# A change to a kernel

A Trainium2 kernel in raw Bass. Each change is traced through the code before it is run; then its result is given, and at the end why.

## The inputs

From the reference program:

~~~python
D_MODEL = 1024
BATCH = 1
SEQ = 256
DEPTH = 2
CHUNK = 64
Q_BLOCK = 128
HEAD_DIM = 64
N_HEADS_DIFF = 4
N_HEADS_SB = 4
N_HEADS_FOX = 4
DIFF_VDIM = 2 * HEAD_DIM
WIDTH_DIFF = N_HEADS_DIFF * DIFF_VDIM
WIDTH_SB = N_HEADS_SB * HEAD_DIM
WIDTH_FOX = N_HEADS_FOX * HEAD_DIM
N_BRANCH = 3
ROPE_THETA = 10000.0
N_EXPERTS = 8
TOP_K = 2
D_FF = 3584
ALPHA = (2 * DEPTH) ** 0.25
BETA = (8 * DEPTH) ** -0.25
N_DENSE = (DEPTH + 1) // 2
N_MOE = DEPTH // 2
SPLIT_SIZES = (
    N_HEADS_DIFF * 2 * HEAD_DIM,
    N_HEADS_DIFF * 2 * HEAD_DIM,
    WIDTH_DIFF,
    WIDTH_SB, WIDTH_SB, WIDTH_SB,
    WIDTH_FOX, WIDTH_FOX, WIDTH_FOX,
    N_HEADS_FOX,
    N_BRANCH * D_MODEL,
)
N_IN = sum(SPLIT_SIZES)
kernel_name = "hybrid_diff_stickbreak_fox_moe_deepnorm"
~~~

The reference program's inputs, by name, type and shape:

~~~text
x: float32 [1, 256, 1024]
ln_in_g: float32 [1024]
ln_in_b: float32 [1024]
w_in: float32 [2, 1024, 6148]
b_forget: float32 [2, 4]
lam_q1: float32 [2, 64]
lam_k1: float32 [2, 64]
lam_q2: float32 [2, 64]
lam_k2: float32 [2, 64]
diff_norm_g: float32 [2, 128]
w_up_diff: float32 [2, 512, 1024]
w_up_sb: float32 [2, 256, 1024]
w_up_fox: float32 [2, 256, 1024]
w_out: float32 [2, 1024, 1024]
ln_mix_g: float32 [2, 1024]
ln_mix_b: float32 [2, 1024]
ln_ffn_g: float32 [2, 1024]
ln_ffn_b: float32 [2, 1024]
w_gate_dense: float32 [1, 1024, 3584]
w_up_dense: float32 [1, 1024, 3584]
w_down_dense: float32 [1, 3584, 1024]
w_router: float32 [1, 1024, 8]
b_router: float32 [1, 8]
w_gate_moe: float32 [1, 8, 1024, 3584]
w_up_moe: float32 [1, 8, 1024, 3584]
w_down_moe: float32 [1, 8, 3584, 1024]
~~~

## The kernel

This version passes the check below. Parts that the changes do not touch are left out, as marked.

~~~python
import math
from collections import namedtuple
from contextlib import ExitStack
import numpy as np
import concourse.bass as bass
from concourse import mybir
F32 = mybir.dt.float32
F32R = mybir.dt.float32r
I32 = mybir.dt.int32
ALU = mybir.AluOpType
ACT = mybir.ActivationFunctionType
AX = mybir.AxisListType.X
P = 128
D = 1024
SEQ = 256
DEPTH = 2
TILES = SEQ // P
KT = D // P
CHUNK = 64
HD = 64
N_EXP = 8
D_FF = 3584
FC = D_FF // 512
# ... lines 24 to 29 stand in the diff
MIX_BASE = [0, MIX_UNITS + ITEM_UNITS]
DENSE_BASE = MIX_UNITS
MOE_BASE = 2 * MIX_UNITS + ITEM_UNITS
U_F, U_GATE, U_UP, U_OUT = 12, 14, 26, 32
SLOTS_A, SLOTS = 7, 16
FIRST_SLOTS = (10, 11, 2, 3, 4, 5, 8, 9, 12, 13, 16, 17, 20, 21, 6, 7, 0, 1, 14, 15, 18, 19)
IN_CAT, IN_UPPER, IN_ACT = 20, 21, 18
RING = tuple(slot for slot in FIRST_SLOTS if slot < SLOTS)
LOOP_SLOTS = 14
HRING, MOE_HRING = 4, 3
KIND = "SSBSSBSS"
POS_RANK = [0, 7, 1, 6, 5, 2, 4, 3]
FIRST_EXPERT = N_EXP - 1
CAP = {"B": 128, "S": 64}
SEQUENCE = [(kind, position) for position, kind in enumerate(KIND)]
STATIC_ITEMS = len(SEQUENCE) - 1
ITEM_AT = [MOE_BASE + ITEM_UNITS * i for i in range(len(SEQUENCE))]
LOOP_BASE = ITEM_AT[STATIC_ITEMS]
LEVELS = 3
OVER, PLACES = 5, LEVELS * N_EXP
POSITIONS = 8 + OVER
Groups = namedtuple("Groups", "width units gate up down")
WHOLE = Groups([1024, 1024, 1024, 512], [4, 4, 4, 2], [0, 8, 20, 32], [4, 12, 24, 34], [16, 28, 36, 40])
SMALL_MIX = 1920
RT = 824
GROUPS = [("diff", 1), ("sb", 1), ("fox", 1), ("diff", 0), ("sb", 0), ("fox", 0)]
BANK = [2, 2, 4, 2, 4, 2]
Q_BLK = {"diff": 0, "sb": 8, "fox": 12}
K_BLK = {"diff": 4, "sb": 10, "fox": 14}
CAT_OFF = {"diff": 0, "sb": 512, "fox": 768}
FREED_BY = [0, 1, 1, 2, 3, 4]
ROUNDS_BEFORE = [0, 2, 4, 6, 7, 8]
ROUNDS = 9
JOB = [(0, 0, 2), (0, 1, 3), (1, 0, 4), (1, 1, 5)]
HEADS_JOB = [(1, 0, 4), (1, 1, 5), (0, 0, 2), (0, 1, 4)]
MERGED_JOB = [(0, 0, 6), (1, 0, 7), (0, 1, 4), (1, 1, 5)]
LATE_JOB = [(0, 0, 4), (0, 1, 5), (1, 0, 6), (1, 1, 7)]
SCATTER_BANKS = (4, 5, 6, 7)
COLS = {}
N_CONST = 0
# ... lines 70 to 76 stand in the diff
def mix_words(k):
    if U_F <= k < U_GATE:
        return 4 * NF
    return 1024 if U_UP <= k < U_OUT and (k - U_UP) % 3 else 2048
def constants():
    c = np.zeros((P, N_CONST), np.float32)
    def put(name, value):
        a, b = COLS[name]
        c[:, a:b] = np.broadcast_to(value, (P, b - a))
    p = np.arange(P)
    s = np.arange(SEQ)
    put("ident", np.eye(P))
    put("tri", np.concatenate([(p[:, None] + P * k <= s[None, :]) for k in range(TILES)], 1))
    put("iota", p[None, :] + 1)
    put("iota64", p[None, :] % 64 + 1)
    put("iota8", np.arange(N_EXP)[None, :])
    put("lower", np.tril(np.ones((N_EXP, N_EXP)), -1).reshape(1, -1))
    put("tie", np.array([1e6 if e == FIRST_EXPERT else 7.0 - e for e in range(N_EXP)])[None, :])
    put("posrank", np.array(POS_RANK)[None, :])
    put("caps", np.array([CAP[k] + CAP["S"] * i for i in range(LEVELS) for k in KIND])[None, :])
    put("overj", np.arange(OVER)[None, :])
    q, k = p[:, None] + P, np.arange(SEQ)[None, :]
    put("mfox", np.where(k <= q, 0.0, NEG))
    put("mdiff", np.where(k // CHUNK <= q // CHUNK, 0.0, NEG))
    put("msb", np.where(k < q, 0.0, NEG))
    half = HD // 2
    inv = (np.float32(10000.0) ** (-np.arange(half, dtype=np.float32) / np.float32(half))).astype(np.float32)
    ang = (s.astype(np.float32)[:, None] * inv[None, :]).astype(np.float32)
# ... lines 105 to 111 stand in the diff
    def put(k, w, r0, r1, c0, c1):
        part = w[:, r0:r1, c0:c1].reshape(DEPTH, -1, P, c1 - c0).transpose(0, 2, 1, 3)
        stream[:, k, :, 0:mix_words(k)] = part.reshape(DEPTH, P, -1)
    for hk in range(2):
        r = 512 * hk
        for cc in range(6):
            put(2 * cc + hk, w_in, r, r + 512, 512 * cc, 512 * cc + 512)
            put(U_GATE + 2 * cc + hk, w_in, r, r + 512, QKV + NF + 512 * cc, QKV + NF + 512 * cc + 512)
        put(U_F + hk, w_in, r, r + 512, QKV, QKV + NF)
        for cc in range(2):
            put(U_OUT + 2 * hk + cc, w_out, r, r + 512, 512 * cc, 512 * cc + 512)
    for cc in range(2):
        for b, w in enumerate((w_up_diff, w_up_sb, w_up_fox)):
            put(U_UP + 3 * cc + b, w, 0, w.shape[1], 512 * cc, 512 * cc + 512)
    return stream
def item_stream(w_gate, w_up, w_down):
    n = w_gate.shape[0]
    stream = np.empty((n, ITEM_UNITS, P, 2048), w_gate.dtype)
    for f in range(FC):
        k = 6 * f - 2 if f else 0
        for j, w in enumerate((w_gate, w_up)):
            part = w[0, :, 512 * f:512 * f + 512].reshape(2, 4, P, 512).transpose(0, 2, 1, 3)
            stream[0, k + 2 * j:k + 2 * j + 2] = part.reshape(2, P, 2048)
        k = 6 * f + 8 if f < FC - 1 else ITEM_UNITS - 2
        part = w_down[0, 512 * f:512 * f + 512, :].reshape(2, 2, P, D).transpose(0, 2, 1, 3)
        stream[0, k:k + 2] = part.reshape(2, P, 2048)
    w0 = 0
    for g in range(4):
        width, units = WHOLE.width[g], WHOLE.units[g]
        for k, w in ((WHOLE.gate[g], w_gate), (WHOLE.up[g], w_up)):
            part = w[1:, :, w0:w0 + width].reshape(n - 1, units, KT // units, P, width)
# ... lines 143 to 182 left out
def build(nc, x, consts, ln_in, w_mix, b_forget, lam_qk, diff_g,
          ln_mix, ln_ffn, w_router, b_router, w_item, out):
    with ExitStack() as ctx:
        cursor = [18 * 1024]
        def at(name, shape, dt, offset):
            return nc.alloc_sbuf_tensor_at(name, shape, dt, offset=offset)
        def size(shape):
            return (int(np.prod(shape[1:])) * 4 + 31) // 32 * 32
        def place(name, shape, dt=F32):
            offset = cursor[0]
            cursor[0] += size(shape)
            return at(name, shape, dt, offset)
        top = 229344 // 64 * 64
        ring_b_at = top - (SLOTS - SLOTS_A - 1) * 8192
        def place_in_b(slot):
            return 14 - slot + 2 * (slot % 2)
        def ring_at(slot):
            return ring_a_at + slot * 8192 if slot <= SLOTS_A else ring_b_at + place_in_b(slot) * 8192
        ring_a_at = cursor[0]
        cursor[0] += SLOTS_A * 8192
        raw_a = at("raw_a", [P, SLOTS_A + 1, 2048], F32, ring_a_at)
        lo_a = at("lo_a", [P, SLOTS_A + 1, 2048], F32R, ring_a_at)
        w_hi_at = cursor[0]
        w_hi = place("w_hi", [P, HRING, 2048], F32R)
        h = place("h", [P, TILES, D])
        act_at = cursor[0]
        act_hi = place("act_hi", [P, KT, SEQ], F32R)
        act_lo = place("act_lo", [P, KT, SEQ], F32R)
        cat_at = cursor[0]
        cat = place("cat", [P, TILES, D])
        small = place("small", [P, 64])
        f_hi = place("f_hi", [P, 2, 4 * NF], F32R)
# ... lines 215 to 220 stand in the diff
        prob_even = place("prob_even", [P, 2048])
        prob_odd = place("prob_odd", [P, 1024])
        gates_at = top - 56 * 1024
        assert cursor[0] <= gates_at, cursor[0]
        cursor[0] = gates_at
        gates = place("gates", [P, TILES, 3, D])
        sb_tmp = place("sb_tmp", [P, 1024])
        wT = place("wT", [P, 2, 4, P])
        v_sb = place("v_sb", [P, TILES, D])
        qkT_at = cursor[0]
        qkT = place("qkT", [P, 16, SEQ])
        assert cursor[0] <= top, cursor[0]
        q_stage = at("q_stage", [P, 2, TILES, 512], F32, p_at)
        ln_gb = at("ln_gb", [P, 2, D], F32, p_at)
        hd_hi = at("hd_hi", [P, KT, SEQ], F32R, qkT_at)
        hd_lo = at("hd_lo", [P, KT, SEQ], F32R, qkT_at + KT * SEQ * 4)
        cursor[0] = gates_at
        d_sig = place("d_sig", [P, TILES, 512])
        d_hid = place("d_hid", [P, TILES, 512])
        dhid_hi = place("dhid_hi", [P, 2, TILES, 4, P], F32R)
        dhid_lo = place("dhid_lo", [P, 2, TILES, 4, P], F32R)
        assert cursor[0] <= gates_at + TILES * 3 * D * 4
        ln_gb_last = at("ln_gb_last", [P, 2, D], F32, ring_at(LAST_PARAMS))
        raw_x = at("raw_x", [P, 2, 2048], F32, w_hi_at + 2 * 8192)
        raw_upper = at("raw_upper", [P, 2048], F32, w_hi_at + 8192)
        raw_cat = at("raw_cat", [P, 2048], F32, cat_at)
        raw_act = at("raw_act", [P, 2, 2048], F32, act_at)
        raw_b = at("raw_b", [P, SLOTS - SLOTS_A - 1, 2048], F32, ring_b_at)
        lo_b = at("lo_b", [P, SLOTS - SLOTS_A - 1, 2048], F32R, ring_b_at)
        x_rt = at("x_rt", [P, KT, SEQ], F32, act_at)
        cursor[0] = act_at
# ... lines 252 to 255 left out
        cursor[0] = shared_at
        rt = place("rt", [P, RT])
        sig_at = cursor[0]
        sig = place("sig", [P, 1024])
        hid_at = cursor[0]
        hid = place("hid", [P, 1024])
        d_at = cursor[0]
        d_hi = place("d_hi", [P, D], F32R)
        d_lo = at("d_lo", [P, D], F32R, hid_at)
        d_end = at("d_end", [P, D], F32, d_at)
        hidT = at("hidT", [P, 6, P], F32, d_at)
        prod = at("prod", [P, 512], F32, sig_at + 512 * 4)
        scat = place("scat", [P, TILES, P], F32R)
        gath = place("gath", [P, TILES, P])
        x_small = at("x_small", [P, KT, 64], F32, cst_at + COLS["tri"][0] * 4)
        assert cursor[0] <= ring_b_at, (cursor[0], ring_b_at)
# ... lines 272 to 282 left out
        def raw_pair(slot):
            if slot >= SLOTS:
                return (raw_act if slot == IN_ACT else raw_x).rearrange("p a n -> p (a n)")
            both = raw_a[:, slot:slot + 2, :] if slot <= SLOTS_A else raw_b[:, place_in_b(slot):place_in_b(slot) + 2, :]
            return both.rearrange("p a n -> p (a n)")
        def w_lo(slot):
            return lo_a[:, slot, :] if slot <= SLOTS_A else lo_b[:, place_in_b(slot), :]
        def w_upper(g):
            return f_hi[:, F_PART[g], :] if g in F_PART else w_hi[:, HI_SLOT[g], :]
        def c(name):
            a, b = COLS[name]
            return cst[:, a:b]
        ident = c("ident")
        iota = c("iota")
        tri = c("tri").rearrange("p (k s) -> p k s", k=TILES)
        used, used_mix = [0], [0]
        sq = sb_tmp[:, 0:512]
        def scratch(n):
            a = used_mix[0]
            used_mix[0] += n
            return small_mix[:, a:a + n]
        def kept(n):
            a = used[0]
            used[0] += n
            return small[:, a:a + n]
        lamq = scratch(DEPTH * 4 * HD).rearrange("p (l m d) -> p l m d", l=DEPTH, m=4)
        diffg = scratch(P)
        bfc = scratch(DEPTH)[0:NF, :]
        diffg2 = scratch(DEPTH * P).rearrange("p (l f) -> p l f", l=DEPTH)
        lam_s = scratch(2)
        lam_e = scratch(2)
        lam = scratch(1)
# ... lines 315 to 321 stand in the diff
        rsum = scratch(8)
        f_row = scratch(SEQ)[0:NF, :]
        assert used_mix[0] <= SMALL_MIX, used_mix[0]
        b_rt = kept(N_EXP)
        mv = kept(TILES * 2).rearrange("p (t m) -> p t m", t=TILES)
        bst = kept(TILES * 12).rearrange("p (t c m) -> p t c m", t=TILES, c=2)
        rv = kept(4)
        idle = kept(1)
        rr = kept(4)
        rn = kept(4)
        half_sums = kept(TILES * 2)
        minus_mean = kept(TILES)
        spread = kept(TILES)
        tiny = kept(1)
        assert used[0] <= 64, used[0]
        rused = [0]
        def route(n):
            a = rused[0]
            rused[0] += n
            return rt[:, a:a + n]
        def by_tile(n):
            return route(TILES * n).rearrange("p (t e) -> p t e", t=TILES)
        logits = by_tile(N_EXP)
        sel = by_tile(N_EXP)
        oh1 = by_tile(N_EXP)
        oh2 = by_tile(N_EXP)
        ahead = by_tile(N_EXP)
        dd = by_tile(1)
        ee = by_tile(1)
        w1 = by_tile(1)
        w2 = by_tile(1)
# ... lines 353 to 374 left out
        def sem(name):
            return ctx.enter_context(nc.semaphore(name))
        s_raw = [sem(f"raw_loaded_{s}") for s in range(SLOTS_A)]
        s_pair = [sem(f"pair_loaded_{s}") for s in range(SLOTS // 2 + 2)]
        s_in_cat = sem("unit_in_cat_loaded")
        s_in_upper = sem("unit_in_upper_loaded")
        s_last = [sem(f"block_{j}_of_last_unit_loaded") for j in range(2)]
        s_hi = sem("hi_split")
        s_lo = sem("lo_split")
        s_used = sem("unit_used")
        s_cst = sem("const_loaded")
        s_par = sem("params_loaded")
        s_x = [sem(f"x_loaded_{t}") for t in range(TILES)]
        s_id = sem("ident_loaded")
        s_gbf = sem("first_ln_params_loaded")
        s_gb = sem("ln_params_loaded")
        s_gbl = sem("last_ln_params_loaded")
        s_lnd = sem("ln_params_used")
        s_h = sem("h_ready")
        s_tp = sem("transposed")
        s_tph = sem("transposed_hi")
        s_tpl = sem("transposed_lo")
        s_y = sem("first_tile_summed")
        s_rv = sem("variance_ready")
        s_rr = sem("root_ready")
        s_mn = sem("mean_ready")
        s_sq = sem("squares_summed")
        s_idle = sem("one_ready")
        s_lam = sem("lambda_sums")
        s_lame = sem("lambda_exps")
        s_rope = sem("rope_done")
        s_qev = sem("qkv_copied")
        s_qt = sem("qk_transposed")
        s_qte = sem("qk_copied")
        s_fx = sem("forget_logit")
# ... lines 410 to 415 stand in the diff
        s_sbl = sem("sb_log_done")
        s_ei = sem("exp_input")
        s_ex = sem("exp_done")
        s_w = sem("weights_ready")
        s_wt = sem("weights_transposed")
        s_wte = sem("weights_copied")
        s_pv = sem("pv_done")
        s_pve = sem("pv_copied")
        s_rms = sem("rms_done")
        s_gl = sem("gate_logits_copied")
        s_sg = sem("gates_done")
        s_gm = sem("branches_gated")
        s_pch = sem("first_branches_added")
        s_half = sem("first_branches_of_right_half_added")
        s_mrg = sem("merged")
        s_dsig = sem("dense_sigmoid")
        s_dgs = sem("dense_silu")
        s_dhd = sem("dense_hidden")
        s_dtr = sem("dense_hidden_transposed")
        s_dth = sem("dense_hidden_hi")
        s_dtl = sem("dense_hidden_lo")
        s_rta = sem("router_tokens_copied_left")
        s_rtv = sem("router_tokens_copied_right")
        s_lg = sem("router_logits")
        s_rd = sem("router_gap")
        s_re = sem("router_exp")
        s_sel = sem("experts_selected")
        s_rk = sem("ranks_summed")
        s_tab = sem("items_listed")
        s_S = sem("gather_matrix")
        s_ga = sem("tokens_gathered")
# ... lines 447 to 483 left out
        class Item:
            def __init__(self, i, turn=None):
# ... lines 486 to 493 left out
                self.at = ITEM_AT[i]
            def unit(self, k):
                return self.at + k if self.turn is None else self.turn * ITEM_UNITS + (self.at + k)
            def split(self, k):
                return SPLIT_INDEX[self.at + k]
            def arrival(self, k):
                semaphore, n = arrival(self.at + k)
# ... lines 501 to 504 left out
            def hi_slot(self, k):
                return HI_SLOT[self.at + k]
            def hi_free(self, k):
                return HI_BEFORE[self.at + k] + 1
# ... lines 509 to 526 left out
        def scores_of(g):
            m, keys = groups_of(*GROUPS[g])
            half = m * keys // 2
# ... lines 530 to 540 left out
        def _(sp):
# ... lines 542 to 574 left out
            sp.dma_start(cst[:, P:N_CONST], consts[:, P:N_CONST]).then_inc(s_cst, 16)
# ... lines 576 to 622 left out
        def _(pool):
            pool.wait_ge(s_raw[3], 16)
            pool.dma_start(lamq, lam_qk.rearrange("(o l) m d -> o l m d", o=1).to_broadcast([P, DEPTH, 4, HD])).then_inc(s_par, 16)
# ... lines 626 to 642 left out
        def _(act):
            link_count = [0]
            def link(ins):
                link_count[0] += 1
                ins.then_inc(s_ach, 1)
                act.wait_ge(s_ach, link_count[0])
# ... lines 649 to 680 left out
            def mixer(l):
# ... lines 682 to 729 left out
                def exps_first(g):
                    kind, t = GROUPS[g]
                    m, keys = groups_of(kind, t)
                    if kind == "sb":
# ... lines 734 to 736 left out
                        buf = prob(g)[:, 0:m * keys]
# ... lines 738 to 740 left out
                def exps(g):
                    kind, t = GROUPS[g]
                    m, keys = groups_of(kind, t)
                    act.wait_ge(s_ei, l * 6 + (g + 1))
                    buf = prob(g)
                    if kind == "sb":
                        nc.scalar.activation(buf[:, 0:m * keys], sb_tmp[:, 0:m * keys], ACT.Exp).then_inc(s_ex, 1)
                        return
                    for j in range(m):
                        ins = nc.scalar.activation(buf[:, j * keys:(j + 1) * keys], buf[:, j * keys:(j + 1) * keys],
# ... lines 751 to 871 left out
            def item(it, before=None, split_from=0, residual=None):
                def splits(first, last, of=it):
                    for k in range(first, last + 1):
                        if of is None or not of.big:
                            return
                        slot = slot_of(of.at + k)
# ... lines 878 to 973 left out
        def _(dve):
            link_count = [0]
            def link(ins):
                link_count[0] += 1
                ins.then_inc(s_dch, 1)
                dve.wait_ge(s_dch, link_count[0])
            def split(g, n=2048):
                slot = slot_of(g)
                dve.wait_ge(s_hi, SPLIT_INDEX[g] + 1)
                nc.vector.tensor_tensor(w_lo(slot)[:, 0:n], raw(slot)[:, 0:n],
                                        w_upper(g)[:, 0:n].bitcast(F32), ALU.subtract).then_inc(s_lo, 1)
# ... lines 985 to 997 left out
            def normalise(src, t, gb):
# ... lines 999 to 1001 left out
                for cols in halves:
                    ins = nc.vector.scalar_tensor_tensor(h[:, t, cols], src[:, t, cols], mv[:, t, 0:1], gb[:, 0, cols],
                                                         ALU.subtract, ALU.mult)
# ... lines 1005 to 1073 left out
            def transposed_lo(job, hi, lo, steps=range(4), layout=JOB):
                for step in steps:
# ... lines 1076 to 1078 left out
                    nc.vector.tensor_tensor(lo[part], ps[:, bank, :].rearrange("p (k n) -> p k n", k=4),
                                            hi[part].bitcast(F32), ALU.subtract).then_inc(s_tpl, 1)
            def mixer(l):
# ... lines 1082 to 1084 left out
                def rope(cc):
                    dve.wait_ge(s_used, nb + (2 * cc + 2))
                    for t in range(TILES):
                        src = ps[:, 2 * cc + t, :].rearrange("p (m h d) -> p m h d", m=8, h=2)
                        dst = q_stage[:, cc, t, :].rearrange("p (m h d) -> p m h d", m=8, h=2)
                        swp = sb_tmp[:, 512 * (t % 2):512 * (t % 2) + 512].rearrange("p (m h d) -> p m h d", m=8, h=2)
                        def table(name, hh):
                            a = COLS[name][0] + HD * t + HD // 2 * hh
                            return cst[:, a:a + HD // 2].unsqueeze(1).to_broadcast([P, 8, HD // 2])
                        for hh in range(2):
                            nc.vector.tensor_tensor(dst[:, :, hh, :], src[:, :, hh, :], table("cos", hh), ALU.mult)
                            ins = nc.vector.tensor_tensor(swp[:, :, hh, :], src[:, :, 1 - hh, :], table("sin", hh), ALU.mult)
# ... lines 1097 to 1112 left out
                nc.vector.tensor_scalar(f_x, ps[0:NF, 6, 0:SEQ], bfc[:, l:l + 1], None, ALU.add).then_inc(s_fx, 1)
                dve.wait_ge(s_fln, l + 1)
                link(nc.vector.scalar_tensor_tensor(f_l, f_x, 0.0, f_l, ALU.min, ALU.subtract))
                nc.vector.tensor_tensor_scan(f_row, f_l, f_l, 0.0, ALU.add, ALU.min).then_inc(s_Fr, 1)
                dve.wait_ge(s_lame, l + 1)
                link(nc.vector.tensor_tensor(lam, lam_e[:, 0:1], lam_e[:, 1:2], ALU.subtract))
                link(nc.vector.tensor_scalar(neg_lam, lam, LAM_INIT[l], -1.0, ALU.add, ALU.mult))
                def group_first(g):
                    kind, t = GROUPS[g]
                    m, keys = groups_of(kind, t)
                    buf = prob(g)[:, 0:m * keys]
                    b3 = buf.rearrange("p (m k) -> p m k", m=m)
                    mask = c("m" + kind)[:, SEQ - keys:SEQ]
                    mask3 = mask.unsqueeze(1).to_broadcast([P, m, keys])
# ... lines 1127 to 1129 left out
                    def score(j):
                        pos = place_of(g, j)
                        o = pos % (m // 2) * keys
                        return z[:, pos // (m // 2), o:o + keys]
                    dve.wait_ge(s_sc, l * 6 + (g + 1))
                    if kind == "sb":
                        u = sb_tmp[:, 0:m * keys]
# ... lines 1137 to 1144 left out
                        ins = nc.vector.tensor_tensor(halves(u), z, halves(buf), ALU.subtract)
# ... lines 1146 to 1161 left out
                    link(nc.vector.tensor_reduce(negmax[:, 0:m], b3, AX, ALU.max, negate=True))
                    dve.sem_inc(s_ei, 1)
                def group_last(g):
                    kind, t = GROUPS[g]
                    m, keys = groups_of(kind, t)
                    if kind == "sb":
                        return
                    b3 = prob(g)[:, 0:m * keys].rearrange("p (m k) -> p m k", m=m)
                    dve.wait_ge(s_ex, l * 6 + (g + 1))
                    link(nc.vector.reciprocal(rsum[:, 0:m], psum_s[:, 0:m]))
                    if kind == "diff":
                        link(nc.vector.tensor_scalar(rsum[:, 4:8], rsum[:, 4:8], neg_lam, None, ALU.mult))
                    ins = nc.vector.tensor_tensor(b3, b3, rsum[:, 0:m].unsqueeze(2).to_broadcast([P, m, keys]), ALU.mult)
                    if kind == "diff":
                        link(ins)
                        ins = nc.vector.tensor_tensor(b3[:, 0:4, :], b3[:, 0:4, :], b3[:, 4:8, :], ALU.add)
                    ins.then_inc(s_w, 1)
                def rms(g, meanwhile=None):
                    t = GROUPS[g][1]
                    o = cat[:, t, 0:512]
                    o3 = o.rearrange("p (h v) -> p h v", h=4)
                    dve.wait_ge(s_pve, l * 6 + (g + 1))
                    link(nc.vector.tensor_tensor(sq, o, o, ALU.mult))
                    link(nc.vector.tensor_reduce(rv[:, 0:4], sq.rearrange("p (h v) -> p h v", h=4), AX, ALU.add))
                    nc.vector.tensor_scalar(rv[:, 0:4], rv[:, 0:4], 0.25 / P, 0.25e-6, ALU.mult, ALU.add).then_inc(s_rv, 1)
                    if meanwhile:
                        meanwhile()
                    refine(4, rn[:, 0:4])
                    link(nc.vector.tensor_tensor(o3, o3, rn[:, 0:4].unsqueeze(2).to_broadcast([P, 4, P]), ALU.mult))
                    nc.vector.tensor_tensor(o3, o3, diffg.unsqueeze(1).to_broadcast([P, 4, P]), ALU.mult).then_inc(s_rms, 1)
                split(nb + U_GATE + 3)
# ... lines 1193 to 1198 stand in the diff
                    group_first(g)
                    split(nb + U_GATE + 2 * g + 3, words(U_GATE + 2 * g + 3))
                    group_last(g)
                    if g == 4:
                        group_first(5)
                    split(nb + U_GATE + 2 * g + 4, words(U_GATE + 2 * g + 4))
                    if g == 2:
                        rms(0)
                split(nb + U_UP + 1, words(U_UP + 1))
                group_last(5)
                rms(3, lambda: transposed_lo(l * 4 + 1, hd_hi, hd_lo, (0, 1), HEADS_JOB))
                split(nb + U_UP + 2, words(U_UP + 2))
                transposed_lo(l * 4 + 1, hd_hi, hd_lo, (2, 3), HEADS_JOB)
                def gated(cc, b):
                    dve.wait_ge(s_used, nb + (U_UP + 3 * cc + b + 1))
                    for t in range(TILES):
                        dve.wait_ge(s_sg, l * 4 + (2 * cc + t + 1))
                        gate = gates[:, t, b, 512 * cc:512 * cc + 512]
                        ins = nc.vector.tensor_tensor(gate, gate, ps[:, 2 * b + t, :], ALU.mult)
                    ins.then_inc(s_gm, 1)
                for b in range(3):
                    split(nb + U_UP + b + 3, words(U_UP + b + 3))
                    gated(0, b)
                dve.wait_ge(s_gm, l * 6 + 3)
                for t in range(TILES):
                    dve.wait_ge(s_pch, l * 2 + (t + 1))
                    m = cat[:, t, 0:512]
                    nc.vector.tensor_tensor(m, m, gates[:, t, 2, 0:512], ALU.add).then_inc(s_mrg, 1)
                split(nb + U_OUT, words(U_OUT))
                gated(1, 0)
# ... lines 1229 to 1260 left out
            def dense():
# ... lines 1262 to 1273 left out
                def hidden_lo(f):
                    dve.wait_ge(s_dth, f + 1)
                    nc.vector.tensor_tensor(dhid_lo[:, f % 2].rearrange("p t b n -> p t (b n)"), ps[:, 2:4, :],
                                            dhid_hi[:, f % 2].rearrange("p t b n -> p t (b n)").bitcast(F32), ALU.subtract).then_inc(s_dtl, 1)
# ... lines 1278 to 1302 left out
            def copy_down_lo(it):
                for half in range(2):
                    cols = slice(512 * half, 512 * half + 512)
                    dve.wait_ge(s_dA, it.n * 2 + (half + 1))
                    nc.vector.tensor_tensor(d_lo[:, cols], ps[:, 4 + half, :], d_hi[:, cols].bitcast(F32), ALU.subtract).then_inc(s_dV, 1)
# ... lines 1308 to 1315 left out
            def tokens_lo(n, banks):
                for b in range(2):
                    dve.wait_ge(s_xh, n * 2 + (b + 1))
                    nc.vector.tensor_tensor(x_lo[:, 4 * b:4 * b + 4, :], ps[:, banks[b], :].rearrange("p (k n) -> p k n", k=4),
                                            x_hi[:, 4 * b:4 * b + 4, :].bitcast(F32), ALU.subtract).then_inc(s_xl, 1)
# ... lines 1321 to 1328 left out
            def item(it, before=None, split_from=0, lists=None):
                def splits(first, last, of=it):
                    for k in range(first, last + 1):
                        if of is None or not of.big:
                            return
                        slot = slot_of(of.at + k)
                        parts = WHOLE_UNIT if k else UNIT_PIECES
                        for piece, cols in enumerate(parts):
                            dve.wait_ge(s_hi, of.split(k) + 2 - len(parts) + piece)
                            nc.vector.tensor_tensor(w_lo(slot)[:, cols], raw(slot)[:, cols], w_hi[:, of.hi_slot(k), cols].bitcast(F32),
                                                    ALU.subtract).then_inc(s_lo, 1)
# ... lines 1340 to 1357 left out
                def hidden_lo(g):
                    if it.big:
                        n = it.of.width[g] // P
                        dve.wait_ge(s_th, it.n * 4 + (g + 1))
                        nc.vector.tensor_tensor(hid_lo[:, 0:n, :].rearrange("p b n -> p (b n)"),
                                                sums(6, n * P),
                                                hid_hi[:, 0:n, :].rearrange("p b n -> p (b n)").bitcast(F32), ALU.subtract).then_inc(s_tl, 1)
# ... lines 1365 to 1386 left out
                hidden_lo(0)
                dve.wait_ge(s_sT, it.n + 1)
                gather_matrix(column(item_rk, it.next_col()), it.x_big())
                if not it.big:
                    dve.wait_ge(s_sTe, it.n + 1)
                    nc.vector.memset(ps[64:128, 4, :], 0.0)
                    nc.vector.memset(ps[0:64, 5, :], 0.0).then_inc(s_zr, 1)
                splits_to(6)
                gate_silu(1)
                splits_to(7)
                if lists and lists[3]:
                    lists[3]()
                splits_to(8)
                hidden(1)
                splits_to(9)
                if lists and lists[4]:
                    lists[4]()
                splits_to(10)
                hidden_lo(1)
                splits_to(11)
                gate_silu(2)
                splits_to(12)
                hidden(2)
                splits_to(13)
                hidden_lo(2)
                splits_to(14)
                gate_silu(3)
                splits_to(15)
                hidden(3)
                splits_to(16)
                hidden_lo(3)
# ... lines 1418 to 1423 stand in the diff
                cols = slice(512 * piece, 512 * piece + 512)
                dve.wait_ge(s_hi, piece + 1)
                nc.vector.tensor_tensor(w_lo(slot_of(0))[:, cols], raw(slot_of(0))[:, cols],
                                        w_upper(0)[:, cols].bitcast(F32), ALU.subtract).then_inc(s_lo, 1)
            def first_normalise(t):
                halves = [slice(0, 512), slice(512, 1024)]
                for cols in halves:
                    ins = nc.vector.scalar_tensor_tensor(h[:, t, cols], h[:, t, cols], mv[:, t, 0:1], ln_gb[:, 0, cols],
                                                         ALU.subtract, ALU.mult)
                link(ins)
                for cols in halves:
                    nc.vector.scalar_tensor_tensor(h[:, t, cols], h[:, t, cols], rn[:, t:t + 1], ln_gb[:, 1, cols],
                                                   ALU.mult, ALU.add).then_inc(s_h, 1)
            for t in range(TILES):
                dve.wait_ge(s_x[t], 16)
                for b in range(2):
                    statistics(h, t, b)
                link(nc.vector.bn_aggr(mv[:, t, :], bst[:, t].rearrange("p c m -> p (c m)")))
            nc.vector.tensor_scalar(rv[:, 0:TILES], mv[:, :, 1], 1e-5, 0.25, ALU.add, ALU.mult).then_inc(s_rv, 1)
            refine(TILES, rn[:, 0:TILES])
            dve.wait_ge(s_gbf, 16)
            first_normalise(0)
            transposed_lo(0, act_hi, act_lo, (0,))
            first_split(0)
            first_split(1)
            transposed_lo(0, act_hi, act_lo, (1,))
            first_split(2)
            first_split(3)
            first_normalise(1)
            transposed_lo(0, act_hi, act_lo, (2,))
            split(1)
            transposed_lo(0, act_hi, act_lo, (3,))
            dve.wait_ge(s_h, norm_done(0, TILES - 1, 1))
# ... lines 1457 to 1462 stand in the diff
            nc.vector.memset(tab, 0.0)
            nc.vector.tensor_copy(vals[:, 4, :], c("iota8"))
            e16 = [P, TILES, N_EXP]
            e88 = [P, N_EXP, N_EXP]
            e288 = [P, TILES, N_EXP, N_EXP]
            def wide(a):
                return a.to_broadcast(e16)
            dve.wait_ge(s_lg, 1)
            link(nc.vector.tensor_tensor(logits, ps[:, 0:TILES, 0:N_EXP], b_rt.unsqueeze(1).to_broadcast(e16), ALU.add))
            other, own = logits.unsqueeze(2).to_broadcast(e288), logits.unsqueeze(3).to_broadcast(e288)
            lower = c("lower").rearrange("p (a b) -> p a b", a=N_EXP).unsqueeze(1).to_broadcast(e288)
            nc.vector.tensor_tensor(pair_gt, other, own, ALU.is_gt)
            link(nc.vector.tensor_tensor(pair_eq, other, own, ALU.is_equal))
            link(nc.vector.tensor_tensor(pair_eq, pair_eq, lower, ALU.mult))
            link(nc.vector.tensor_tensor(pair_gt, pair_gt, pair_eq, ALU.add))
            link(nc.vector.tensor_reduce(ahead, pair_gt, AX, ALU.add))
            link(nc.vector.tensor_scalar(sel, ahead, 1.5, None, ALU.is_lt))
            dve.sem_inc(s_sel, 1)
            link(nc.vector.tensor_scalar(oh1, ahead, 0.0, None, ALU.is_equal))
            link(nc.vector.tensor_tensor(oh2, sel, oh1, ALU.subtract))
            link(nc.vector.tensor_tensor(ahead, oh2, oh1, ALU.subtract))
            link(nc.vector.tensor_tensor(ahead, ahead, logits, ALU.mult))
            nc.vector.tensor_reduce(dd.rearrange("p t e -> p (t e)"), ahead, AX, ALU.add).then_inc(s_rd, 1)
            dve.wait_ge(s_rk, 1)
            link(nc.vector.tensor_tensor(rkm, ps[:, 6, 0:TILES * N_EXP].rearrange("p (t e) -> p t e", t=TILES), sel, ALU.mult))
            gather_matrix(lambda t: rkm[:, t, FIRST_EXPERT:FIRST_EXPERT + 1], False)
            link(nc.vector.tensor_copy(cnt, ps[:, 7, 0:N_EXP]))
            def positions():
                link(nc.vector.scalar_tensor_tensor(key, cnt, 8.0, c("tie"), ALU.mult, ALU.add))
                pair = prod[:, 0:64].rearrange("p (a b) -> p a b", a=N_EXP)
# ... lines 1493 to 1523 left out
            def overflow():
# ... lines 1525 to 1528 left out
                nc.vector.tensor_tensor(halves[:, 0:2], item_rk[:, :, 0:N_EXP].unsqueeze(2).to_broadcast([P, 2, LEVELS, N_EXP]),
                                        caps.unsqueeze(1).to_broadcast([P, 2, LEVELS, N_EXP]), ALU.subtract)
                link(nc.vector.tensor_copy(halves[:, 2:5], tab[:, 2:5, 0:N_EXP].unsqueeze(2).to_broadcast([P, 3, LEVELS, N_EXP])))
                link(nc.vector.tensor_tensor_scan(inc, ov2, ov2, 0.0, ALU.add, ALU.max))
                link(nc.vector.tensor_tensor(exc, inc, ov2, ALU.subtract))
# ... lines 1534 to 1580 left out
        def _(pe):
            def product(dst, xh, xl, wh, wl, start, stop):
                nc.tensor.matmul(dst, xh, wh, start=start, stop=False)
                nc.tensor.matmul(dst, xh, wl, start=False, stop=False)
                return nc.tensor.matmul(dst, xl, wh, start=False, stop=stop)
# ... lines 1586 to 1648 left out
            def mixer(l):
# ... lines 1650 to 1659 left out
                def unit_pair(cc, parts_of):
                    g = nb + 2 * cc
                    pe.wait_ge(s_lo, SPLIT_INDEX[g + 1] + 1)
                    for c0, t, bank, o in parts_of:
                        for kt in range(KT):
                            wh, wl = parts(g + kt // 4)
                            a = kt % 4 * 512 + c0
                            dst = ps[:, bank, o:o + 256]
                            if t is None:
                                ins = product(dst, wh[:, a:a + P], wl[:, a:a + P], act_hi[:, kt, :], act_lo[:, kt, :],
                                              kt == 0, kt == KT - 1)
                            else:
                                ins = product(dst, act_hi[:, kt, t * P:t * P + P], act_lo[:, kt, t * P:t * P + P],
# ... lines 1673 to 1681 left out
                    if cc in (4, 5):
                        pe.wait_ge(s_qev, l * 4 + (cc - 3))
                    b = 2 * (cc % 2)
                    turned = [(P * k, None, b + k // 2, 256 * (k % 2)) for k in range(4)]
                    if 0 < cc < 3:
                        for hk in range(2):
                            unit(nb + 2 * cc + hk, (b, b + 1), range(4 * hk, 4 * hk + 4), 512, act_hi, act_lo, hk == 0, hk == 1)
                    elif cc == 3:
                        unit_pair(cc, turned)
                    elif cc == 4:
                        unit_pair(cc, [(0, t, b, 256 * t) for t in range(TILES)] + turned[2:])
                    elif cc == 5:
                        unit_pair(cc, turned[:2] + [(256, t, b + 1, 256 * t) for t in range(TILES)])
                    if cc in (1, 2):
                        qk_transposes(cc - 1)
                for hk in range(2):
                    g = nb + U_F + hk
                    pe.wait_ge(s_lo, SPLIT_INDEX[g] + 1)
                    wh, wl = parts(g)
                    for j in range(4):
                        kt = 4 * hk + j
                        ins = product(ps[0:NF, 6, 0:SEQ], wh[:, NF * j:NF * j + NF], wl[:, NF * j:NF * j + NF],
                                      act_hi[:, kt, :], act_lo[:, kt, :], kt == 0, kt == KT - 1)
                    ins.then_inc(s_used, 1)
                def scores(g):
                    kind, t = GROUPS[g]
                    m, keys = groups_of(kind, t)
                    if g == 0:
                        pe.wait_ge(s_qte, l * 2 + 2)
                        pe.wait_ge(s_qev, l * 4 + 4)
# ... lines 1712 to 1718 stand in the diff
                        o = pos % (m // 2) * keys
                        return z[:, pos // (m // 2), o:o + keys]
                    for blk in range(m // 2):
                        for j in (2 * blk, 2 * blk + 1):
                            r = HD * (j % 2)
                            q = qkT[r:r + HD, Q_BLK[kind] + blk, t * P:t * P + P]
                            k = qkT[r:r + HD, K_BLK[kind] + blk, 0:keys]
# ... lines 1726 to 1733 stand in the diff
                    m, keys = groups_of(kind, t)
                    buf = prob(g)
                    if kind == "sb":
                        pe.wait_ge(s_ex, l * 6 + (g + 1))
                    else:
                        pe.wait_ge(s_w, l * 4 + {0: 1, 2: 2, 3: 3, 5: 4}[g])
                    if g == 0:
                        pe.wait_ge(s_Fc, l + 1)
                    else:
                        pe.wait_ge(s_pve, l * 6 + (g if t else g - 1))
                    for r in range(t + 1):
                        for hh in range(4):
                            o = (hh if kind == "diff" else place_of(g, hh)) * keys + r * P
                            ins = nc.tensor.transpose(ps[:, turned_bank(g, r), hh * P:hh * P + P], buf[:, o:o + P], ident)
                        ins.then_inc(s_wt, 1)
                def heads(g):
                    kind, t = GROUPS[g]
                    pe.wait_ge(s_wte, l * ROUNDS + (ROUNDS_BEFORE[g] + t + 1))
                    width = P if kind == "diff" else HD
                    for hh in range(4):
                        for r in range(t + 1):
                            v0 = CAT_OFF[kind] + hh * width
                            ins = nc.tensor.matmul(ps[:, heads_bank(g), hh * width:(hh + 1) * width],
                                                   wT[:, turned_bank(g, r) - 6, hh, :],
                                                   v_sb[:, r, v0:v0 + width], start=(r == 0), stop=(r == t))
                    ins.then_inc(s_pv, 1)
                def gate_unit(g, hk):
                    unit(nb + U_GATE + 2 * g + hk, (0, 1), range(4 * hk, 4 * hk + 4), 512, act_hi, act_lo, hk == 0, hk == 1)
                pe.wait_ge(s_qev, l * 4 + 3)
                gate_unit(0, 0)
                scores(0)
                gate_unit(0, 1)
                pe.wait_ge(s_Fr, l + 1)
                for t in range(TILES):
                    ins = nc.tensor.transpose(ps[:, 7, NF * t:NF * t + NF], f_row[:, t * P:t * P + P], ident[0:NF, 0:NF])
# ... lines 1769 to 1913 left out
            def item(it, before=None):
                def project(g, first, bank, second_half=None):
                    units, width = it.of.units[g], it.of.width[g]
                    n, cols = KT // units, min(512, width)
                    for u in range(units):
# ... lines 1919 to 1921 left out
                        slot = slot_of(it.at + k)
# ... lines 1923 to 1948 left out
                def down(g, units=None):
# ... lines 1950 to 1955 left out
                    for u in units or range(it.of.units[g]):
                        k = it.of.down[g] + u
                        slot = slot_of(it.at + k)
# ... lines 1959 to 2063 left out
def kernel(**inputs):
# ... lines 2065 to 2069 left out
    sent = {
# ... lines 2071 to 2075 left out
        "lam_qk": _np.stack([a["lam_q1"], a["lam_k1"], a["lam_q2"], a["lam_k2"]], axis=1),
        "diff_g": a["diff_norm_g"],
        "ln_mix": _np.stack([a["ln_mix_g"], a["ln_mix_b"]], axis=1),
        "ln_ffn": _np.stack([a["ln_ffn_g"], a["ln_ffn_b"]], axis=1),
# ... lines 2080 to 2091 left out
    args.append(nc.dram_tensor("out_h", (1, SEQ, D), F32, kind="ExternalOutput").ap())
# ... lines 2093 to 2095 left out
~~~

## The check

Each version is built for the chip and then run in the instruction-level simulator with its race detector on. The run must end, and the outputs must be finite and agree with the reference within bounds. A version can fail by a data race, a semaphore race, a deadlock, NaN or inf, wrong values, a read of memory that it has not written, or a refusal by the build. The simulator fills memory that was never written with NaN and refuses most reads of bytes that still belong to an earlier tile.

## Change 1, to the kernel above

~~~diff
--- before.py
+++ after.py
@@ -24,6 +24,7 @@
 ALPHA = (2 * DEPTH) ** 0.25
 QKV = 3072
 NF = 4
+LO_ROW = 96
 NEG = -1e30
 LAM_INIT = [0.8 - 0.6 * math.exp(-0.3 * l) for l in range(DEPTH)]
 MIX_UNITS, ITEM_UNITS = 36, 42
@@ -70,7 +71,7 @@
 for _name, _n in (("ident", P), ("tri", TILES * SEQ), ("iota", P), ("iota64", P), ("iota8", N_EXP),
                   ("lower", N_EXP * N_EXP), ("tie", N_EXP), ("posrank", N_EXP), ("caps", PLACES), ("overj", OVER),
                   ("mfox", 256), ("mdiff", 256), ("msb", 256),
-                  ("cos", TILES * HD), ("sin", TILES * HD), ("negsel", NF * P)):
+                  ("cos", TILES * HD), ("sin", TILES * HD), ("align", 3), ("negsel", NF * P)):
     COLS[_name] = (N_CONST, N_CONST + _n)
     N_CONST += _n
 PARAM_LOADS = 6
@@ -105,7 +106,8 @@
     cos, sin = np.cos(ang), np.sin(ang)
     put("cos", np.concatenate([np.tile(cos[P * t:P * t + P], (1, 2)) for t in range(TILES)], 1))
     put("sin", np.concatenate([np.concatenate([-sin[P * t:P * t + P], sin[P * t:P * t + P]], 1) for t in range(TILES)], 1))
-    put("negsel", np.repeat(-np.eye(P, NF), P, axis=1))
+    both = np.eye(P, NF) + np.eye(P, NF, -LO_ROW)
+    put("negsel", np.repeat(-both, P, axis=1))
     return c
 def mixer_stream(w_in, w_up_diff, w_up_sb, w_up_fox, w_out):
     stream = np.zeros((DEPTH, MIX_UNITS, P, 2048), w_in.dtype)
@@ -215,6 +217,7 @@
         cst_at = cursor[0]
         cst = place("cst", [P, N_CONST])
         shared_at = (cst_at + COLS["mfox"][0] * 4 + 31) // 32 * 32
+        small_mix_at = cursor[0]
         small_mix = place("small_mix", [P, SMALL_MIX])
         p_at = cursor[0]
         ln_at = p_at
@@ -315,7 +318,9 @@
         lprod = scratch(2 * HD).rearrange("p (m d) -> p m d", m=2)
         neg_lam = scratch(1)
         f_x = scratch(SEQ)[0:NF, :]
+        f_pair = at("f_pair", [P, SEQ], F32R, small_mix_at + used_mix[0] * 4)
         f_l = scratch(SEQ)[0:NF, :]
+        negsel = at("negsel", [P, NF * P], F32R, cst_at + COLS["negsel"][0] * 4)
         f_col = scratch(8).rearrange("p (t m) -> p t m", t=TILES)
         negmax = scratch(8)
         psum_s = scratch(8)
@@ -410,6 +415,7 @@
         s_fln = sem("forget_softplus")
         s_F = sem("forget_sums_turned")
         s_Fr = sem("forget_sums")
+        s_Fp = sem("forget_sums_in_parts")
         s_Fc = sem("forget_col_copied")
         s_sc = sem("scores_done")
         s_scr = sem("scores_read")
@@ -1193,6 +1199,8 @@
                 group_first(0)
                 dve.wait_ge(s_F, l + 1)
                 nc.vector.tensor_copy(f_col, ps[:, 7, 0:TILES * NF].rearrange("p (t f) -> p t f", t=TILES)).then_inc(s_Fc, 1)
+                link(nc.vector.tensor_copy(f_pair[0:NF, :], f_row))
+                nc.vector.tensor_tensor(f_pair[LO_ROW:LO_ROW + NF, :], f_row, f_pair[0:NF, :].bitcast(F32), ALU.subtract).then_inc(s_Fp, 1)
                 group_last(0)
                 split(nb + U_GATE + 4)
                 for g in range(1, 5):
@@ -1418,6 +1426,7 @@
                 if it.x_big():
                     tokens_lo(it.n + 1, it.next_banks())
                     splits(0, 2, it.next_split())
+            nc.vector.memset(f_pair[:].bitcast(F32), 0.0)
             nc.vector.memset(tiny, 0.25e-5)
             nc.vector.memset(idle, 1.0).then_inc(s_idle, 1)
             def first_split(piece):
@@ -1457,6 +1466,7 @@
             dve.sem_inc(s_lnd, 1)
             split(2)
             dve.wait_ge(s_cst, 16)
+            nc.vector.tensor_copy(negsel[:, :], c("negsel"))
             mixer(0)
             dense()
             mixer(1)
@@ -1712,7 +1722,7 @@
                     else:
                         pe.wait_ge(s_scr, l * 6 + FREED_BY[g])
                     if kind == "fox" and g == 2:
-                        pe.wait_ge(s_Fr, l + 1)
+                        pe.wait_ge(s_Fp, l + 1)
                     z = scores_of(g)
                     def dst(j):
                         pos = place_of(g, j)
@@ -1726,8 +1736,8 @@
                             ins = nc.tensor.matmul(dst(j), q, k, start=True, stop=kind != "fox")
                         if kind == "fox":
                             for j in (2 * blk, 2 * blk + 1):
-                                a = COLS["negsel"][0] + j * P
-                                ins = nc.tensor.matmul(dst(j), cst[0:NF, a:a + P], f_row[:, 0:keys], start=False, stop=True)
+                                ins = nc.tensor.matmul(dst(j), negsel[0:LO_ROW + NF, j * P:j * P + P], f_pair[0:LO_ROW + NF, 0:keys],
+                                                       start=False, stop=True)
                     ins.then_inc(s_sc, 1)
                 def turn_weights(g):
                     kind, t = GROUPS[g]
~~~

### Trace

1. The hunks, in order.
- `LO_ROW = 96`: a new constant.
- `COLS`: three `align` words before `negsel`; `N_CONST` grows by 3.
- `put("negsel", ...)`: -1 now stands in row j and in row 96+j of block j.
- `small_mix_at`: records the offset of `small_mix`.
- `f_pair` (F32R, [128, 256]) is placed on the bytes of `f_l`; `negsel` (F32R, [128, 512]) is placed on the `negsel` columns of `cst`.
- `s_Fp`: a new semaphore.
- DVE `mixer`: a copy of `f_row` into `f_pair[0:4]`, then a subtraction into `f_pair[96:100]` that increments `s_Fp`.
- DVE start: a memset of all of `f_pair`.
- DVE after `s_cst`: a copy from `c("negsel")` into `negsel`.
- PE `scores`: the fox wait moves from `s_Fr` to `s_Fp`.
- PE fox matmul: operands become `negsel[0:100, ...]` and `f_pair[0:100, 0:keys]`, both F32R.

2. Offsets. The columns before `negsel` add up to 128+512+128+128+8+64+8+8+24+5 = 1013, plus 768 for the masks, plus 256 for cos and sin: 2037. With `align` the start is word 2040, byte 8160 = 255 × 32. `N_CONST` goes from 2549 to 2552 words. 10196 bytes rounded up to 32 is 10208, and 2552 × 4 is 10208 exactly, so `cst` keeps its size and nothing after it moves. `mfox` stands before `align`, so `shared_at` is unchanged. The scratch before `f_pair` is 512+128+2+256+2+2+1+128+1+256 = 1288 words, byte 5152 = 161 × 32. No scratch word is added. Both new tensors are aligned and inside their hosts.

3. The selector values. `np.eye(P, NF, -LO_ROW)` has ones at (96+j, j). After `np.repeat`, block j of 128 columns holds -1 in rows j and 96+j and zero elsewhere. The product over 100 rows is -(f_pair[j] + f_pair[96+j]) = -(hi + lo) = -f_row[j], the old value. Rows 4 to 95 are multiplied by zero, so they must be finite. The memset covers all 128 partitions, and the printed writers of `f_l` touch only partitions 0 to 3. The `align` columns receive no `put` and stay zero from `np.zeros`.

4. Legality of the subtraction. Its inputs `f_row` and `f_pair[0:NF]` both start at partition 0. The Trainium skill, "VectorE: DVE Perf Modes", has the back end refuse differing start partitions of SBUF inputs; here they are equal, and the two-quadrant hang condition is not met either. The output starts at 96, a quadrant start. The matmul operands both start at partition 0 with K = 100, both F32R. Whether a group may open with an fp32 matmul and go on with an F32R one, the Trainium skill does not say.

5. The memset goes through `.bitcast(F32)` into a tensor that an F32R matmul later reads in rows 4 to 95. Whether the build demands that every producer of an F32R operand writes as F32R, the Trainium skill does not say. This stays an open build risk and is not counted as a finding.

6. Counts of `s_Fp`. One increment per `mixer` call: 1 in layer 0, 2 in layer 1. PE waits `l + 1` at g = 2 only; g = 5, the second fox group, follows on PE behind that wait. Is there a cycle? The increment follows `group_first(0)`, which needs `s_sc` from `scores(0)`, and `dve.wait_ge(s_F, l + 1)`, which needs the `f_row` transposes; both come before `scores(2)` on PE. The counts match and no cycle forms.

7. Reads of `f_row` by the new copy. The scan increments `s_Fr`; PE does `pe.wait_ge(s_Fr, l + 1)` and transposes; DVE waits on `s_F`. The increment of `s_F` is in left-out lines, but the existing `f_col` copy reads the transposes' bank behind the same wait. The scan is therefore complete before the copy reads `f_row` and overwrites the bytes of `f_l`. The `link` on the copy orders the subtraction's read of `f_pair[0:NF]`.

8. Overwriting `f_pair[0:4]` in layer 1. The same bytes are rewritten as `f_l` by ScalarE (left out) after `s_fx`, and by the linked `scalar_tensor_tensor`. The `s_fx` increment of layer 1 comes on DVE after `dve.wait_ge(s_sc, l * 6 + (g + 1))` of `group_first(5)` in layer 0, value 6, which the last fox matmul raises. The layer 0 reads are finished. `f_pair[0:4]` and `f_pair[96:100]` are written again under their own name before `s_Fp` reaches 2. Rows 4 to 95 are written only once, at the start; the printed placements `rt` to `gath` from `shared_at` overlay this area only after `mixer(1)`.

9. The memset against its neighbours. It carries no increment of its own. Two instructions later `nc.vector.memset(idle, 1.0).then_inc(s_idle, 1)` signals, and many `link` waits follow before `mixer(0)`. The ScalarE write of `f_l` hangs on `s_fx`, far later. The memset is covered.

10. The copy of `negsel`. It reads and writes the same bytes element for element, after `dve.wait_ge(s_cst, 16)`, so the DMA has landed. An exact in-place copy is not the partial overlap the vector page warns of. Does anything order its write before the PE read? The copy has no increment, but PE waits on `s_Fp`, incremented by a later DVE instruction, with several `link` waits between (for example `link(...f_l...)`, `link(...lam...)`). The queue is strict FIFO per "PSUM — Partial Sum Buffer". No printed line reads `c("negsel")` after the copy, since the old `cst[0:NF, a:a + P]` read is removed. The bytes are written under the name `negsel` before the first read.

11. The removed `s_Fr` wait on PE. PE still waits on `s_Fr` before the transposes, and the fox matmul no longer reads `f_row`. `group_last(0)`, the next DVE work, touches `rsum` and `prob(0)`, not `f_pair`. PSUM destinations and the `start`/`stop` flags are unchanged.

12. Aliasing by name. `f_l` is accessed through `small_mix` and `f_pair` through its own tensor. In layer 0 the memset under `f_pair` precedes the writes of `f_l` under `small_mix`, and every read of `f_l` follows such a write. `f_pair[0:4]` is read only after its own copy. Rows 4 to 95 carry no printed write under another name. `cst` is read elsewhere only in columns outside 2040 to 2552.

13. Weighing. Space is unchanged, the counts agree, the arithmetic reproduces -f_row, and each new access has an order. The open points are build rules on F32R producers (step 5) and on mixed dtypes in one group (step 4), which no printed line settles. The riskiest new access is the PE read of `f_pair[0:100]` and `negsel`; it is closed by `pe.wait_ge(s_Fp, l + 1)` together with the opening memset. The version is expected to pass, with a build refusal as the most likely alternative.

Verdict before the run: it passes the check (chance of passing: 66 in 100).

### Result

The version passed the check.

## Why change 1 passed

A near version read memory that it had not written, or went out of bounds:

~~~text
RuntimeError: Attempt to read data for sbuf tensor cst_r_59 (id: 16) accessed memory that's potentially conflicting with
  - cst_58 (line 190, 
~~~

From that version to this one:

~~~diff
--- before.py
+++ after.py
@@ -25,5 +25,5 @@
 QKV = 3072
 NF = 4
-LO_ROW = 32
+LO_ROW = 96
 NEG = -1e30
 LAM_INIT = [0.8 - 0.6 * math.exp(-0.3 * l) for l in range(DEPTH)]
@@ -72,5 +72,5 @@
                   ("lower", N_EXP * N_EXP), ("tie", N_EXP), ("posrank", N_EXP), ("caps", PLACES), ("overj", OVER),
                   ("mfox", 256), ("mdiff", 256), ("msb", 256),
-                  ("cos", TILES * HD), ("sin", TILES * HD), ("negsel", NF * P)):
+                  ("cos", TILES * HD), ("sin", TILES * HD), ("align", 3), ("negsel", NF * P)):
     COLS[_name] = (N_CONST, N_CONST + _n)
     N_CONST += _n
@@ -217,5 +217,4 @@
         cst_at = cursor[0]
         cst = place("cst", [P, N_CONST])
-        negsel = at("cst_r", [P, N_CONST], F32R, cst_at)[:, COLS["negsel"][0]:COLS["negsel"][1]]
         shared_at = (cst_at + COLS["mfox"][0] * 4 + 31) // 32 * 32
         small_mix_at = cursor[0]
@@ -320,6 +319,7 @@
         neg_lam = scratch(1)
         f_x = scratch(SEQ)[0:NF, :]
-        f_pair = at("small_mix_r", [P, SMALL_MIX], F32R, small_mix_at)[:, used_mix[0]:used_mix[0] + SEQ]
+        f_pair = at("f_pair", [P, SEQ], F32R, small_mix_at + used_mix[0] * 4)
         f_l = scratch(SEQ)[0:NF, :]
+        negsel = at("negsel", [P, NF * P], F32R, cst_at + COLS["negsel"][0] * 4)
         f_col = scratch(8).rearrange("p (t m) -> p t m", t=TILES)
         negmax = scratch(8)
@@ -1427,5 +1427,5 @@
                     tokens_lo(it.n + 1, it.next_banks())
                     splits(0, 2, it.next_split())
-            nc.vector.memset(f_pair[0:2 * LO_ROW, :].bitcast(F32), 0.0)
+            nc.vector.memset(f_pair[:].bitcast(F32), 0.0)
             nc.vector.memset(tiny, 0.25e-5)
             nc.vector.memset(idle, 1.0).then_inc(s_idle, 1)
@@ -1467,4 +1467,5 @@
             split(2)
             dve.wait_ge(s_cst, 16)
+            nc.vector.tensor_copy(negsel[:, :], c("negsel"))
             mixer(0)
             dense()
~~~

The easiest place to break was the fox matmul's read of `negsel[0:LO_ROW + NF, ...]`. The DMA `sp.dma_start(cst[:, P:N_CONST], ...)` writes those bytes under the name `cst`, and the matmul reads them through a second tensor placed on the same address. The line that keeps it right is `nc.vector.tensor_copy(negsel[:, :], c("negsel"))`: it follows `dve.wait_ge(s_cst, 16)`, rewrites the bytes under the name `negsel`, and precedes the `s_Fp` increment that PE waits for.

The near version had no such copy. It declared `at("cst_r", [P, N_CONST], F32R, cst_at)` and no printed line writes `cst_r`. The message names that pair: a read of `cst_r_59` conflicting with `cst_58`. It does not name the instruction; the reader is likely the fox matmul, the one printed reader of `negsel`.

The deciding rule is the checker's, from the message and the check: most reads are refused where the bytes still belong to another tensor. The passing version also narrows the alias to the 512 `negsel` columns, from byte 8160 of `cst`. The copy with the whole-tensor alias kept was not run. In the code before the change the matmul read `cst[0:NF, a:a + P]` under the name the DMA wrote. The simulator pass settles nothing about how the chip treats F32R operands.

The trace in hindsight. Step 10 decided it: it asked who writes the bytes under the name `negsel` before the first read and found the copy behind `s_cst`, ordered to PE through `s_Fp`. Step 12 did the same for `f_pair`. One sentence of step 12 is false as written: rows 4 to 95 of `f_pair` do carry a printed write under another name. Counted from `cst_at`, `d_lo` spans bytes 11456 to 15552 and `f_pair` starts at byte 15360, so the write of `d_lo[:, cols]` in `copy_down_lo` covers the first 192 bytes of those rows. Step 8 placed such overlays after `mixer(1)`, behind the last read of `f_pair`, so the verdict stands.

The pass settles the open doubts of steps 4 and 5 for the build and simulator only: the mixed fp32 and F32R group and the memset through `.bitcast(F32)` were accepted. Steps 7, 8 and 9 rested on left-out lines (the `s_F` increment, the ScalarE write of `f_l`); step 7 and step 8 marked this, step 9 did not.

To carry over. When a change places a second tensor with `at(...)` on bytes that a DMA or engine writes under another name, find an instruction that writes those bytes under the new name, ordered after the original write and before the first read through the new name.
